# A change to a kernel

A Trainium2 kernel in raw Bass. Each change is traced through the code before it is run; then its result is given, and at the end why.

## The inputs

From the reference program:

~~~python
D_MODEL = 1024
BATCH = 1
SEQ = 512
DEPTH = 1
N_MEM = 256
GDN_HEADS = 8
GDN_DK = 128
GDN_DV = 128
GDN_KW = GDN_HEADS * GDN_DK
GDN_VW = GDN_HEADS * GDN_DV
SHORT_CONV = 4
CHUNK = 64
CONV_CH = D_MODEL
CONV_WIDTH = 31
XATTN_HEADS = 4
XATTN_HD = D_MODEL // XATTN_HEADS
D_FF = 2816
QKV_W = 2 * GDN_KW + GDN_VW
IN_SIZES = (QKV_W, GDN_VW, GDN_HEADS, GDN_HEADS, 2 * CONV_CH, 2 * D_MODEL)
IN_WIDTH = QKV_W + GDN_VW + 2 * GDN_HEADS + 2 * CONV_CH + 2 * D_MODEL
DN_ALPHA = (2 * DEPTH) ** 0.25
DN_BETA = (8 * DEPTH) ** -0.25
LN_EPS = 1e-5
RMS_EPS = 1e-6
_first_inputs = first_inputs
_narrow_inputs = first_inputs
HEAD_DIM = 64
RET_HEADS = 8
NSA_HEADS = 8
NSA_KV_HEADS = 2
NSA_GROUP = NSA_HEADS // NSA_KV_HEADS
D_RET = RET_HEADS * HEAD_DIM
D_NSA = NSA_HEADS * HEAD_DIM
D_MIX = D_RET + D_NSA
D_KV = NSA_KV_HEADS * HEAD_DIM
N_BRANCH = 3
RET_CHUNK = 128
ROPE_THETA = 10000.0
CMP_BLOCK = 32
CMP_STRIDE = 16
CMP_HIDDEN = 256
SLC_BLOCK = 64
SLC_TOPK = 16
EPS = 1e-6
def setup_inputs(seed=0):
    out = dict(first_inputs(seed))
    for name, value in second_inputs(seed + 1).items():
        if name != "x":
            out[name + "_2"] = value
    for name, value in third_inputs(seed + 2).items():
        if name != "x":
            out[name + "_3"] = value
    return out
def setup_inputs(seed=0):
    import zlib
    import numpy as np
    out = dict(_drawn_inputs(seed))
    spreads = {}
    factors = {'b_gate_3': 8.0}
    for name, (base, spread) in spreads.items():
        noise = np.random.default_rng([zlib.crc32(name.encode()), seed]).standard_normal(out[name].shape)
        drawn = base * np.exp(spread * noise) if base else spread * noise
        out[name] = __import__('jax').numpy.asarray(drawn.astype(out[name].dtype))
    for name, factor in factors.items():
        out[name] = (out[name] * factor).astype(out[name].dtype)
    return out
~~~

## The kernel

This version passes the check below. Parts that the changes do not touch are left out, as marked.

~~~python
import numpy as np
import concourse.bass as bass
from concourse import mybir
F32 = mybir.dt.float32
F32R = mybir.dt.float32r
ACT = mybir.ActivationFunctionType
ALU = mybir.AluOpType
AX = mybir.AxisListType
P = 128
T = 512
D = 1024
KC = D // P
NT = T // P
# ... lines 14 to 22 left out
CHUNK = 64
# ... lines 24 to 46 left out
FIRST_TILE, TILES = {}, {}
N_TILES = 0
for _name, _n in STREAM:
    FIRST_TILE[_name], TILES[_name] = N_TILES, _n
# ... lines 51 to 67 left out
class Signal:
    def __init__(self, sem):
        self.sem, self.base, self.pending, self.times = sem, 0, 0, 1
    def at(self, n):
        return n + self.base
    def n(self, by=1, times=1):
        self.pending += by * times
        return by
# ... lines 76 to 79 left out
        at = (nc.sbuf_base + 63) // 64 * 64
# ... lines 81 to 84 left out
        self.whi = place("weights_hi", [P, 2, 16, P], F32R, at + 2 * tile)
        self.wlo = place("weights_lo", [P, 2, 16, P], F32R, at + 4 * tile)
        at += 6 * tile
        self.xhi = place("x_hi", [P, KC, T], F32R, at)
        self.xlo = place("x_lo", [P, KC, T], F32R, at + KC * T * 4)
# ... lines 90 to 105 left out
        self.ps = nc.alloc_psum_tensor("psum", [P, 8, 512], F32)
    def s(self, name):
        if name not in self.signals:
            self.signals[name] = Signal(self.nc.alloc_semaphore(name))
        return self.signals[name]
# ... lines 111 to 120 left out
def span(names):
    names = [names] if isinstance(names, str) else names
    return FIRST_TILE[names[0]], sum(TILES[n] for n in names)
def tile_loop(eng, names, body, unroll=False, peeled=0):
    first, n = span(names)
    pairs = (n - peeled - 2) // 2
    done = peeled
    if pairs >= 2 and not unroll:
        with eng.Fori(0, pairs) as i:
            for j in range(2):
                g = first + peeled + j
                body(2 * i + (peeled + j), 2 * i + g, i + (g // 2 + 1), g % 2, pairs)
        done += 2 * pairs
    for t in range(done, n):
        g = first + t
        body(t, g, g // 2 + 1, g % 2, 1)
def stream_load(K, sp, name, between=None):
    raw_loaded, lo_ready = [K.s("raw_loaded_0"), K.s("raw_loaded_1")], K.s("lo_ready")
    def body(t, g, uses, slot, times):
        if between:
            between(sp, t)
        if isinstance(g, int) and g + 2 >= N_TILES:
            return
        sp.wait_ge(lo_ready.sem, g + 1)
        sp.dma_start(K.raw[:, slot, :, :], K.dram["stream"][bass.ds(g + 2, 1) if not isinstance(g, int)
                                                           else slice(g + 2, g + 3)].rearrange(
            "a p k n -> (a p) k n")).then_inc(raw_loaded[slot].sem, 16)
    tile_loop(sp, name, body, between is not None)
def split_hi(K, act, g, uses, slot, times):
    if isinstance(g, int) and g >= N_TILES:
        return
    act.wait_ge(K.s(f"raw_loaded_{slot}").sem, uses * 16)
    if not isinstance(g, int) or g >= 2:
        act.wait_ge(K.s("tile_done").sem, g - 1)
    K.nc.scalar.activation(K.whi[:, slot, :, :], K.raw[:, slot, :, :], ACT.Copy).then_inc(K.s("hi_ready").sem, 1)
def stream_split_lo(K, pool, name, after=None, ahead=False):
    def body(t, g, uses, slot, times):
        if after and t > 0:
            after(pool, t - 1)
        if isinstance(g, int) and g + 1 >= N_TILES:
            return
        pool.wait_ge(K.s("hi_ready").sem, g + 2)
        K.nc.gpsimd.tensor_tensor(K.wlo[:, 1 - slot, :, :], K.raw[:, 1 - slot, :, :],
                                  K.whi[:, 1 - slot, :, :].bitcast(F32),
                                  ALU.subtract).then_inc(K.s("lo_ready").sem, 1)
    if ahead == "half":
        split_lo_half(K, pool, span(name)[0] + 1, 1)
    tile_loop(pool, name, body, after is not None, int(bool(ahead)))
    if after:
        after(pool, span(name)[1] - 1)
def stream_act(K, act, name, evac=None, unroll=False, first=None, ahead=False):
    def body(t, g, uses, slot, times):
        if not (ahead and isinstance(t, int) and t == 0):
            split_hi(K, act, g + 1, uses + slot, 1 - slot, times)
        if first and isinstance(t, int) and t == 0:
            first()
        if evac:
            evac(t, g, slot, times)
    if ahead:
        body(0, span(name)[0], span(name)[0] // 2 + 1, span(name)[0] % 2, 1)
    tile_loop(act, name, body, unroll, int(bool(ahead)))
def stream_dve(K, dve, name, evac, unroll=False):
    tile_loop(dve, name, lambda t, g, uses, slot, times: evac(t, g, slot, times), unroll)
def three_products(K, out, whi, wlo, xhi, xlo, start, stop):
# ... lines 185 to 190 stand in the diff
    done = [K.s("first_done"), K.s("tile_done")]
    def body(t, g, uses, slot, times):
        pe.wait_ge(K.s("lo_ready").sem, g + 1)
        for j in range(2):
            pe.wait_ge(free[j].sem, free[j].at(t + (t0 - 1)))
            for k in range(KC):
                last = three_products(K, K.ps[:, 2 * slot + j, :n], K.whi[:, slot, 8 * j + k, :],
                                      K.wlo[:, slot, 8 * j + k, :], xhi[:, k, :n], xlo[:, k, :n],
                                      k == 0, k == KC - 1)
            last.then_inc(done[j].sem, 1)
            if mid and j == 0:
                mid(pe, t)
    if split:
        g = span(name)[0]
        slot = g % 2
        pe.wait_ge(K.s("lo_ready").sem, g + 1)
        for j in range(2):
            pe.wait_ge(free[j].sem, free[j].at(t0 - 1))
        for k in range(KC):
            if k == 0 and ready == "x_split":
                pe.wait_ge(K.s("x_hi_done").sem, K.s("x_hi_done").at(1))
                for j in range(2):
                    for n_, w in enumerate((K.whi, K.wlo)):
                        K.nc.tensor.matmul(K.ps[:, 2 * slot + j, :n], w[:, slot, 8 * j, :], xhi[:, 0, :n], start=n_ == 0, stop=False)
                pe.wait_ge(K.s(ready).sem, K.s(ready).at(1))
                for j in range(2):
                    K.nc.tensor.matmul(K.ps[:, 2 * slot + j, :n], K.whi[:, slot, 8 * j, :], xlo[:, 0, :n], start=False, stop=False)
                continue
            pe.wait_ge(K.s(ready).sem, K.s(ready).at(k + 1))
            for j in range(2):
                last = three_products(K, K.ps[:, 2 * slot + j, :n], K.whi[:, slot, 8 * j + k, :],
                                      K.wlo[:, slot, 8 * j + k, :], xhi[:, k, :n], xlo[:, k, :n],
                                      k == 0, k == KC - 1)
                if k == KC - 1:
                    last.then_inc(done[j].sem, 1)
    tile_loop(pe, name, body, peeled=peeled or int(split))
def wait_bank(K, eng, g, j):
    eng.wait_ge(K.s(("first_done", "tile_done")[j]).sem, g + 1)
def phase_start(K):
    nc, dram = K.nc, K.dram
    with nc.Block() as block:
        @block.sync
        def _(sp):
            for k, signal in ((0, K.s("reloaded")), (4, K.s("raw_loaded_0"))):
                sp.dma_start(K.raw[:, 0].rearrange("p (j k) n -> p j k n", k=KC)[:, :, k:k + 4, :],
                             dram["stream"][0].rearrange("p (j k) n -> p j k n", k=KC)[:, :, k:k + 4, :]).then_inc(signal.sem, signal.n(16) if k == 0 else 16)
# ... lines 237 to 242 left out
        def _(act):
            nc.scalar.nop().then_inc(K.s("bank_free_0").sem, K.s("bank_free_0").n(2))
        @block.vector
        def _(dve):
            nc.vector.nop().then_inc(K.s("bank_free_1").sem, K.s("bank_free_1").n(2))
    K.end_block()
class FirstSplit:
    def __init__(self, K):
        self.K = K
    def columns(self, tensor, k, n):
        return tensor[:, 0].rearrange("p (j k) n -> p j k n", k=KC)[:, :, k:k + n, :]
    def act(self, act):
        K, s = self.K, self.K.s
        act.wait_ge(s("reloaded").sem, s("reloaded").at(0))
        K.nc.scalar.activation(self.columns(K.whi, 0, 4), self.columns(K.raw, 0, 4), ACT.Copy).then_inc(s("half_hi").sem, s("half_hi").n())
        act.wait_ge(s("raw_loaded_0").sem, 16)
        K.nc.scalar.activation(self.columns(K.whi, 4, 4), self.columns(K.raw, 4, 4), ACT.Copy).then_inc(s("hi_ready").sem, 1)
        for c in range(2, KC):
# ... lines 261 to 264 left out
            K.nc.scalar.activation(K.xhi[:, c, :], K.A[:, c, :], ACT.Copy).then_inc(s("x_hi_act").sem, s("x_hi_act").n())
        split_hi(K, act, 1, 1, 1, 1)
    def pool(self, pool):
        K, s = self.K, self.K.s
        for k in range(0, KC, 2):
            pool.wait_ge((s("half_hi") if k < 4 else s("hi_ready")).sem, 1)
            K.nc.gpsimd.tensor_tensor(self.columns(K.wlo, k, 2), self.columns(K.raw, k, 2), self.columns(K.whi, k, 2).bitcast(F32),
                                      ALU.subtract).then_inc(s("norm_sum" if k < 6 else "lo_ready").sem, s("norm_sum").n() if k < 6 else 1)
    def dve(self, dve):
        dve.wait_ge(self.K.s("x_in_0").sem, 16)
        split_chunks(self.K, dve, 0, own=2)
    def pe(self, pe):
        K, s = self.K, self.K.s
        for j in range(2):
            pe.wait_ge(s(f"bank_free_{j}").sem, s(f"bank_free_{j}").at(-1))
        for k in range(KC):
            pe.wait_ge((s("half_hi") if k < 4 else s("hi_ready")).sem, 1)
            pe.wait_ge(s("x_split").sem, s("x_split").at(k + 1))
            for j in range(2):
                K.nc.tensor.matmul(K.ps[:, j, :], K.whi[:, 0, 8 * j + k, :], K.xhi[:, k, :], start=k == 0, stop=False)
                K.nc.tensor.matmul(K.ps[:, j, :], K.whi[:, 0, 8 * j + k, :], K.xlo[:, k, :], start=False, stop=False)
            pe.wait_ge(s("norm_sum" if k < 6 else "lo_ready").sem, k // 2 + 1 if k < 6 else 1)
            for j in range(2):
                last = K.nc.tensor.matmul(K.ps[:, j, :], K.wlo[:, 0, 8 * j + k, :], K.xhi[:, k, :], start=False, stop=k == KC - 1)
                if k == KC - 1:
                    last.then_inc(s(("first_done", "tile_done")[j]).sem, 1)
def split_ready(K, dve, c, unit, x, ready, n):
    hi, lo = x
    done, split = K.s("y_hi_done"), K.s("y_split")
    dve.wait_ge(ready.sem, ready.at(n))
    K.nc.vector.tensor_copy(hi[:, c, :], K.A[:, unit, :]).then_inc(done.sem, done.n())
    dve.wait_ge(done.sem, done.at(c + 1))
    K.nc.vector.tensor_tensor(lo[:, c, :], K.A[:, unit, :], hi[:, c, :].bitcast(F32), ALU.subtract).then_inc(
        split.sem, split.n())
def split_chunks(K, dve, unit, n=KC, width=T, x=None, own=KC):
    s, other = K.s("x_hi_done"), K.s("x_hi_act")
    xhi, xlo = x or (K.xhi, K.xlo)
    units = unit if isinstance(unit, list) else [unit + c for c in range(n)]
    for c in range(n + 1):
        if c < min(n, own):
            K.nc.vector.tensor_copy(xhi[:, c, :width], K.A[:, units[c], :width]).then_inc(s.sem, s.n())
        if c == 0:
            continue
        c -= 1
        if c < own:
            dve.wait_ge(s.sem, s.at(c + 1))
        else:
            dve.wait_ge(other.sem, other.at(c - own + 1))
        K.nc.vector.tensor_tensor(xlo[:, c, :width], K.A[:, units[c], :width],
                                  xhi[:, c, :width].bitcast(F32), ALU.subtract).then_inc(
            K.s("x_split").sem, K.s("x_split").n())
def cast_chunks(K, act, unit, own, width=T, x=None):
    s = K.s("x_hi_act")
    xhi, xlo = x or (K.xhi, K.xlo)
    units = unit if isinstance(unit, list) else [unit + c for c in range(KC)]
    for c in range(own, KC):
        K.nc.scalar.activation(xhi[:, c, :width], K.A[:, units[c], :width], ACT.Copy).then_inc(s.sem, s.n())
def phase_ffn_in(K, name, weight=0.5, norm=None):
    nc = K.nc
# ... lines 324 to 329 stand in the diff
            if isinstance(norm, FirstSplit):
                sp.dma_start(K.vecs[:, :], K.dram["vecs"]).then_inc(K.s("loaded").sem, 16)
                sp.dma_start(K.mats[:, :, :], K.dram["mats"]).then_inc(K.s("loaded").sem, 16)
                sp.dma_start(K.small[:, 0:320], K.dram["small"]).then_inc(K.s("loaded").sem, 16)
            stream_load(K, sp, name)
            if isinstance(norm, FirstSplit):
                sp.wait_ge(K.s("loaded").sem, 48)
        @block.gpsimd
        def _(pool):
            if norm:
                norm.pool(pool)
            stream_split_lo(K, pool, name, ahead=ahead)
        @block.tensor
# ... lines 343 to 357 stand in the diff
        def _(dve):
# ... lines 359 to 367 stand in the diff
                nc.vector.nop().then_inc(K.s("bank_free_1").sem, K.s("bank_free_1").n(1, times))
                at = bass.ds(t, 1) if not isinstance(t, int) else slice(t, t + 1)
                nc.vector.tensor_copy(K.hhi[:, at, :], h[:, slot:slot + 1, :]).then_inc(hhi_ready.sem, hhi_ready.n(1, times))
# ... lines 371 to 377 stand in the diff
    first, n = FIRST_TILE[name], TILES[name]
    whole = n - 4
    norm = ShiftNorm(K, first + n - 1, lambda eng, c: eng.wait_ge(s("sum_taken").sem, s("sum_taken").at(c + 1)),
                     K.pair[:, 0:8, :], K.pair[:, 8:12, :], 0, whole)
    with nc.Block() as block:
        @block.sync
        def _(sp):
            stream_load(K, sp, name)
        @block.gpsimd
        def _(pool):
            stream_split_lo(K, pool, name, after=norm.pool_tile)
            norm.pool_last(pool)
        @block.scalar
        def _(act):
            stream_act(K, act, name, lambda t, g, slot, times: norm.act_tile(act, t), True)
            norm.act_last(act)
        @block.tensor
        def _(pe):
            def by_features(t, g, uses, slot, times):
                pe.wait_ge(K.s("lo_ready").sem, g + 1)
                for j in range(2):
                    f = bass.ds(2 * t + j, 1) if not isinstance(t, int) else slice(2 * t + j, 2 * t + j + 1)
                    for m in range(KC):
                        last = three_products(K, K.ps[:, m:m + 1, :], K.whi[:, slot, 8 * j + m, :],
                                              K.wlo[:, slot, 8 * j + m, :], K.hhi[:, f, :], K.hlo[:, f, :],
                                              isinstance(t, int) and t == 0 and j == 0, False)
                    last.then_inc(K.s(("first_done", "tile_done")[j]).sem, 1)
            def by_chunk(q, g, slot):
                pe.wait_ge(K.s("lo_ready").sem, g + 1)
                for j in range(2):
                    for k in range(8):
                        f = 2 * whole + k
                        last = three_products(K, K.ps[:, 2 * q + j, :], K.whi[:, slot, 8 * j + k, :], K.wlo[:, slot, 8 * j + k, :],
                                              K.hhi[:, f, :], K.hlo[:, f, :], False, k == 7)
                    last.then_inc(K.s(("first_done", "tile_done")[j]).sem, 1)
                    if j == 0:
                        norm.pe_mid(pe, q)
            by_features(0, first, 0, first % 2, 1)
            loops = (whole - 1) // 2
            with pe.Fori(0, loops) as i:
                for j in range(2):
                    by_features(2 * i + (1 + j), 2 * i + (first + 1 + j), 0, (first + 1 + j) % 2, loops)
            for t in range(1 + 2 * loops, whole):
                by_features(t, first + t, 0, (first + t) % 2, 1)
            for q in range(4):
                by_chunk(q, first + whole + q, (first + whole + q) % 2)
            norm.pe_last(pe)
        @block.vector
        def _(dve):
            for m in range(KC):
                wait_bank(K, dve, first + whole + m // 2, m % 2)
                norm.dve_ahead(dve, m)
                nc.vector.scalar_tensor_tensor(K.A[:, m, :], K.A[:, m, :], ALPHA, K.ps[:, m, :], ALU.mult,
                                               ALU.add).then_inc(s("sum_taken").sem, s("sum_taken").n())
# ... lines 432 to 434 left out
class ShiftNorm:
    MEAN, VAR, FACTOR, EARLY = 4, 5, 7, 2
    def __init__(self, K, last, wait_chunk, squares, scratch, shift_bank, t0=0, alpha=ALPHA):
        self.K, self.last, self.wait_chunk, self.squares, self.t0, self.alpha = K, last, wait_chunk, squares, t0, alpha
# ... lines 439 to 442 left out
    def centre(self, c, scale):
        s = self.K.s("centred")
        self.K.nc.vector.scalar_tensor_tensor(self.chunk(c), self.shift, -2.0 / scale, self.chunk(c), ALU.mult, ALU.add).then_inc(s.sem, s.n())
# ... lines 446 to 454 left out
    def dve_chunk(self, dve, c):
        K, s, v = self.K, self.K.s, self.K.nc.vector
# ... lines 457 to 459 left out
        if c == 1:
            self.wait_chunk(dve, 0)
            v.tensor_tensor(self.total, self.chunk(0), self.chunk(1), ALU.add).then_inc(s("shift_sum").sem, s("shift_sum").n())
        elif c < 4:
            dve.wait_ge(s("shift_sum").sem, s("shift_sum").at(c - 1))
            v.tensor_tensor(self.total, self.total, self.chunk(c), ALU.add).then_inc(s("shift_sum").sem, s("shift_sum").n())
# ... lines 466 to 469 left out
        if c in (5, 6):
# ... lines 471 to 473 left out
            v.tensor_tensor(self.moved, self.chunk(4) if c == 5 else self.moved, self.chunk(c), ALU.add).then_inc(
                s("moved_sum").sem, s("moved_sum").n())
    def dve_last(self, dve):
        K, s, v = self.K, self.K.s, self.K.nc.vector
# ... lines 478 to 488 left out
        K, s = self.K, self.K.s
# ... lines 490 to 494 left out
        K, s, mm = self.K, self.K.s, self.K.nc.tensor.matmul
# ... lines 496 to 520 left out
        K, s = self.K, self.K.s
# ... lines 522 to 524 left out
    def add_squares(self, pool, chunks):
        s = self.K.s
        for c in chunks:
# ... lines 528 to 530 left out
            self.K.nc.gpsimd.tensor_tensor(self.total_sq, self.squares[:, 0, :] if c == 1 else self.total_sq, self.squares[:, c, :],
                                           ALU.add).then_inc(s("square_sum").sem, s("square_sum").n())
# ... lines 533 to 539 left out
def split_hi_half(K, act, g, half):
    if g >= N_TILES:
        return
    slot, rows = g % 2, slice(8 * half, 8 * half + 8)
    if not half:
        act.wait_ge(K.s(f"raw_loaded_{slot}").sem, (g // 2 + 1) * 16)
        act.wait_ge(K.s("tile_done").sem, g - 1)
    ins = K.nc.scalar.activation(K.whi[:, slot, rows, :], K.raw[:, slot, rows, :], ACT.Copy)
    if half:
        ins.then_inc(K.s("hi_ready").sem, 1)
def hi_ahead(K, act, name):
    for half in range(2):
        split_hi_half(K, act, FIRST_TILE[name] + 1, half)
def lo_ahead(K, pool, name):
    for half in range(2):
        split_lo_half(K, pool, FIRST_TILE[name] + 1, half)
def split_lo_half(K, pool, g, half):
    if g >= N_TILES:
        return
    slot, rows = g % 2, slice(8 * half, 8 * half + 8)
    pool.wait_ge(K.s("hi_ready").sem, g + 1)
    ins = K.nc.gpsimd.tensor_tensor(K.wlo[:, slot, rows, :], K.raw[:, slot, rows, :], K.whi[:, slot, rows, :].bitcast(F32),
                                    ALU.subtract)
    if half:
        ins.then_inc(K.s("lo_ready").sem, 1)
class ShiftedAffine:
    def __init__(self, K, g, b, split=True, hi="x_hi_done", done="x_split"):
        self.hi, self.done = hi, done
        self.K, self.g, self.b, self.split = K, g, b, split
    def act(self, act, chunks=range(KC)):
        K, s = self.K, self.K.s
        for c in chunks:
            act.wait_ge(s("scaled").sem, s("scaled").at(c + 1))
            x, kw = K.A[:, c, :], {"bias": K.vec(self.b, c), "scale": K.vec(self.g, c)}
            if self.split:
                K.nc.scalar.activation(K.xhi[:, c, :], x, ACT.Identity, **kw).then_inc(s(self.hi).sem, s(self.hi).n())
            K.nc.scalar.activation(x, x, ACT.Identity, **kw).then_inc(s("normed").sem, s("normed").n())
    def dve(self, dve, same_block=False):
        K, s, v, early = self.K, self.K.s, self.K.nc.vector, ShiftNorm.EARLY
# ... lines 579 to 590 left out
    def pool(self, pool, chunks=range(KC)):
        K, s = self.K, self.K.s
        for c in chunks:
            pool.wait_ge(s(self.hi).sem, s(self.hi).at(c + 1))
            pool.wait_ge(s("normed").sem, s("normed").at(c + 1))
            K.nc.gpsimd.tensor_tensor(K.xlo[:, c, :], K.A[:, c, :], K.xhi[:, c, :].bitcast(F32), ALU.subtract).then_inc(
                s(self.done).sem, s(self.done).n())
class ConvNorm:
    MEAN, VAR, SHIFT, FACTOR = 4, 5, 6, 7
# ... lines 600 to 602 left out
        self.K = K
# ... lines 604 to 613 left out
        K, s, mm = self.K, self.K.s, self.K.nc.tensor.matmul
# ... lines 615 to 636 left out
        K, s = self.K, self.K.s
# ... lines 638 to 647 left out
        K, s = self.K, self.K.s
# ... lines 649 to 660 left out
    def act_gate(self, act):
        K, s = self.K, self.K.s
        g = FIRST_TILE["conv_out"] + 1
        act.wait_ge(s(f"raw_loaded_{g % 2}").sem, (g // 2 + 1) * 16)
        act.wait_ge(s("first_done").sem, g - 1)
        K.nc.scalar.activation(K.whi[:, g % 2, 0:8, :], K.raw[:, g % 2, 0:8, :], ACT.Copy).then_inc(
# ... lines 667 to 677 left out
    def add(self, pool, total, first, other, signal, c):
# ... lines 679 to 681 left out
        self.K.nc.gpsimd.tensor_tensor(total, first if c == 1 else total, other, ALU.add).then_inc(s.sem, s.n())
# ... lines 683 to 691 left out
        K, s = self.K, self.K.s
# ... lines 693 to 706 left out
        K, s, v = self.K, self.K.s, self.K.nc.vector
# ... lines 708 to 724 left out
def split_one(K, dve, c, unit, ready, n):
    dve.wait_ge(ready.sem, ready.at(n))
    K.nc.vector.tensor_copy(K.xhi[:, c, :], K.A[:, unit, :]).then_inc(K.s("x_hi_done").sem, K.s("x_hi_done").n())
def split_lows(K, pool, first_unit, also=None):
    for c in range(KC):
# ... lines 730 to 732 left out
        K.nc.gpsimd.tensor_tensor(K.xlo[:, c, :], K.A[:, first_unit + c, :], K.xhi[:, c, :].bitcast(F32),
                                  ALU.subtract).then_inc(K.s("x_split").sem, K.s("x_split").n())
class Affine:
    def __init__(self, K, src, g, b, func=ACT.Identity, split=True):
        self.K, self.src, self.g, self.b, self.func, self.split = K, src, g, b, func, split
    def act(self, act):
        K, s = self.K, self.K.s
        for c in range(KC):
# ... lines 741 to 743 left out
            K.nc.scalar.activation(K.xhi[:, c, :], x, self.func, bias=K.vec(self.b, c), scale=K.vec(self.g, c)).then_inc(
# ... lines 745 to 750 left out
        K, s = self.K, self.K.s
# ... lines 752 to 757 left out
def phase_stream(K, label, names, pe=None, act=None, dve=None, load=None, load_next=None, pe_last=None, presplit=None, presplit_to=None, width=T,
                 norm=None, beside=None, shift=None, ahead=False, between=None):
    with K.nc.Block() as block:
# ... lines 761 to 789 left out
        def _(act_):
            if norm:
                norm.act(act_)
            def evac(t, g, slot, times):
                if act:
                    act(act_, t, g, slot)
                if shift:
                    shift.act_tile(act_, t)
# ... lines 798 to 821 left out
def phase_glu(K):
    nc, s = K.nc, K.s
    sg = K.A[:, 48:50, :]
    def act(act, t, g, slot):
# ... lines 826 to 831 left out
        nc.scalar.activation(sg[:, slot, :], K.ps[:, 2 * slot + 1, :], ACT.Sigmoid).then_inc(s("sigmoid").sem, s("sigmoid").n())
    def dve(dve, t, g, slot):
# ... lines 834 to 838 left out
        nc.vector.nop().then_inc(*free_bank(K, 0))
        nc.vector.nop().then_inc(*free_bank(K, 1))
# ... lines 841 to 850 left out
def phase_projections(K):
# ... lines 852 to 854 left out
    norm = ConvNorm(K)
# ... lines 856 to 882 left out
    done, kept, squared = s("long_done"), s("long_kept"), s("squared")
# ... lines 884 to 898 left out
    def long_conv():
        latest = {}
        for n, (c, back) in enumerate(tap_order()):
            w, acc = K.vec("conv_w", 8 * (CONV_WIDTH - 1 - back) + c), accumulator(c)
            if back == 0:
# ... lines 904 to 907 left out
                if c < norm.AFTER:
                    ins = nc.vector.tensor_scalar(acc, K.A[:, 8 + c, :], w, K.vec("conv_b", c), ALU.mult, ALU.add)
                else:
                    nc.vector.wait_ge(s("shift_kept").sem, s("shift_kept").at(2))
                    ins = nc.vector.scalar_tensor_tensor(acc, K.A[:, 8 + c, :], w, K.ps[:, norm.SHIFT, :], ALU.mult, ALU.subtract)
            else:
                nc.vector.wait_ge(done.sem, done.at(latest[c]))
                ins = nc.vector.scalar_tensor_tensor(acc[:, back:], K.A[:, 8 + c, :T - back], w, acc[:, back:], ALU.mult, ALU.add)
            ins.then_inc(done.sem, done.n())
            latest[c] = n + 1
            yield
    def copy_conv(act, taps):
        while copy_conv.next < KC and order.index((copy_conv.next, CONV_WIDTH - 1)) < taps:
            c = copy_conv.next
            act.wait_ge(done.sem, done.at(order.index((c, CONV_WIDTH - 1)) + 1))
# ... lines 923 to 929 left out
    def dve(dve, t, g, slot):
        if t == 0:
            GdnGates(K).take(dve)
        if t < 12:
            short = s("short_done")
            for j in range(2):
# ... lines 936 to 940 left out
                for tap in range(SHORT_CONV - 1, -1, -1):
# ... lines 942 to 945 left out
                    else:
                        dve.wait_ge(short.sem, short.at(4 * c + back))
                        nc.vector.scalar_tensor_tensor(acc[:, back:], bank[:, :T - back], w, acc[:, back:],
                                                       ALU.mult, ALU.add).then_inc(short.sem, short.n())
                dve.wait_ge(short.sem, short.at(4 * c + 4))
                nc.vector.nop().then_inc(*free_bank(K, j))
        else:
            for j in range(2):
# ... lines 954 to 956 left out
                nc.vector.nop().then_inc(*free_bank(K, j))
# ... lines 958 to 960 left out
def phase_conv_out(K):
# ... lines 962 to 967 left out
    def dve(dve, t, g, slot):
        if t == 0:
            dve.wait_ge(s("reloaded").sem, s("reloaded").at(16))
        for j in range(2):
            c = 2 * t + j
            wait_bank(K, dve, g, j)
            nc.vector.scalar_tensor_tensor(K.A[:, 8 + c, :], K.ps[:, 2 * slot + j, :], K.vec("b_conv_out", c),
                                           K.A[:, c, :], ALU.add, ALU.mult).then_inc(*free_bank(K, j))
# ... lines 976 to 979 left out
class GdnGates:
    def __init__(self, K):
        self.K, self.by_token, self.a_in, self.b_in = K, K.ps[:, 6, 0:64], K.ps[:, 4, 0:32], K.ps[:, 4, 32:64]
    def f(self, at, n=32):
# ... lines 984 to 988 left out
    def link(self, dve, ins, n):
        step = self.K.s("gates_dve")
        ins.then_inc(step.sem, step.n())
        dve.wait_ge(step.sem, step.at(n))
    def take(self, dve):
        K = self.K
        K.nc.vector.tensor_copy(self.f(AB, 64), self.by_token).then_inc(K.s("ab_copied").sem, K.s("ab_copied").n())
    def pe_start(self, pe):
        K, s = self.K, self.K.s
# ... lines 998 to 1007 left out
        K, f, by_head, link, v = self.K, self.f, self.by_head, self.link, self.K.nc.vector
# ... lines 1009 to 1019 left out
        K, f, link, v = self.K, self.f, self.link, self.K.nc.vector
# ... lines 1021 to 1027 left out
    def act_first(self, act):
        K, f, a = self.K, self.f, self.K.nc.scalar
        done, dve_done = K.s("gates_act"), K.s("gates_dve")
        act.wait_ge(dve_done.sem, dve_done.at(3))
        a.activation(f(T1 + 32), f(T1 + 32), ACT.Exp).then_inc(done.sem, done.n())
        act.wait_ge(done.sem, done.at(1))
        a.activation(f(T1 + 64), f(T1 + 32), ACT.Ln, bias=K.eps(1.0)).then_inc(done.sem, done.n())
        a.activation(f(T1 + 96, 4), K.vec("a_log", 0, 4), ACT.Exp).then_inc(done.sem, done.n())
        a.activation(f(BETA), self.b_in, ACT.Sigmoid).then_inc(done.sem, done.n())
    def act_last(self, act):
        K, f, a = self.K, self.f, self.K.nc.scalar
        done, dve_done = K.s("gates_act"), K.s("gates_dve")
        act.wait_ge(dve_done.sem, dve_done.at(7))
        a.activation(f(BG), f(GC), ACT.Exp).then_inc(done.sem, done.n())
        act.wait_ge(dve_done.sem, dve_done.at(8))
        a.activation(f(KD), f(KD), ACT.Exp).then_inc(done.sem, done.n())
    def pe_last(self, pe):
        K = self.K
# ... lines 1046 to 1049 left out
def phase_head_norm(K, label, items, scratch, eps=RMS_EPS, after=None, store=False, source=None):
# ... lines 1051 to 1111 left out
def phase_gdn_matrices(K):
# ... lines 1113 to 1118 left out
    with nc.Block() as block:
# ... lines 1120 to 1133 left out
        def _(dve):
            def masked(h):
                dve.wait_ge(s("mat_sum").sem, s("mat_sum").at(h + 1))
                nc.vector.tensor_tensor(tiles_of(w(DEC, h)), tiles_of(K.ps[:, 4 * (h % 2), :]), over_tiles(K.mat("chunk_neg")),
                                        ALU.add).then_inc(s("mat_dec").sem, s("mat_dec").n())
# ... lines 1139 to 1339 left out
def phase_gdn_scan(K):
# ... lines 1341 to 1351 left out
    def half(x, side):
        at = P * (items[x][0] % NT) + CHUNK * side
        return slice(at, at + CHUNK)
# ... lines 1355 to 1357 left out
        at = 2 * P * k + P * side
# ... lines 1359 to 1362 left out
    TURNED = [0, 1, 4, 5, 6, 7]
    with nc.Block() as blk:
        @blk.vector
        def _(dve):
            nc.vector.memset(W[:, 4:6, :], 0.0).then_inc(s("scan_zero").sem, s("scan_zero").n())
            def correct(x):
# ... lines 1369 to 1373 left out
                nc.vector.tensor_tensor(W[:, g, 0:2 * P].rearrange("p (k n) -> p k n", n=P), values,
                                        K.ps[:, g, 0:2 * P].rearrange("p (k n) -> p k n", n=P),
                                        ALU.add).then_inc(s("scan_vc").sem, s("scan_vc").n())
            correct(0)
            for x, (n, g) in enumerate(items):
# ... lines 1379 to 1381 left out
                nc.vector.tensor_tensor(by_head(state(n + 1, g)), by_head(W[:, 2 + g, :]), kv, ALU.add).then_inc(
# ... lines 1383 to 1386 left out
            for y, u in enumerate(finish):
                heads, tokens = u - u % 2, slice(NT * CHUNK * (u % 2), NT * CHUNK * (u % 2) + NT * CHUNK)
                dve.wait_ge(s("scan_turned").sem, s("scan_turned").at(y + 1))
                turned = K.ps[:, TURNED[y % 6], :].rearrange("p (i s c) -> p s i c", s=2, c=CHUNK)
# ... lines 1391 to 1396 left out
        def _(pool):
            pool.wait_ge(s("scan_zero").sem, s("scan_zero").at(1))
            for x, (n, g) in enumerate(items):
                if x >= 2:
                    pool.wait_ge(s("scan_state").sem, s("scan_state").at(x - 1))
                gate = last_gate[:, 2 * g:2 * g + 2, n // NT, n % NT, :].unsqueeze(3).broadcast_to([P, 2, 2, P])
                nc.gpsimd.tensor_tensor(by_head(W[:, 2 + g, :]), by_head(state(n, g)), gate, ALU.mult).then_inc(
# ... lines 1404 to 1476 left out
def phase_mix_memory(K):
# ... lines 1478 to 1481 left out
    memory = K.mem_hi, K.mem_lo
    norm = ShiftedAffine(K, "ln2_g", "ln2_b", hi="q_hi_done", done="q_split")
    shift = ShiftNorm(K, FIRST_TILE["mix_out"] + 3, lambda eng, c: eng.wait_ge(s(f"bank_free_{c % 2}").sem, s(f"bank_free_{c % 2}").at(c // 2 + 5)),
# ... lines 1485 to 1533 left out
    def dve(dve, t, g, slot):
        if t == 0:
            dve.wait_ge(s("reloaded").sem, s("reloaded").at(16))
            dve.wait_ge(s("x_split").sem, s("x_split").at(KC))
# ... lines 1538 to 1543 left out
        for j in range(2):
            wait_bank(K, dve, g, j)
            if t >= 4:
                c = 2 * (t - 4) + j
                shift.dve_ahead(dve, c)
                nc.vector.scalar_tensor_tensor(K.A[:, c, :], K.A[:, c, :], ALPHA, K.ps[:, 2 * slot + j, :], ALU.mult,
                                               ALU.add).then_inc(*free_bank(K, j))
# ... lines 1551 to 1558 left out
            nc.vector.tensor_tensor(K.A[:, 8 + c, :], K.A[:, 8 + c, :], K.A[:, 16 + c, :], ALU.add).then_inc(
# ... lines 1560 to 1583 left out
def phase_xo(K):
    nc, s = K.nc, K.s
    shift = ShiftNorm(K, FIRST_TILE["xo"] + 3, lambda eng, c: eng.wait_ge(s(f"bank_free_{c % 2}").sem, s(f"bank_free_{c % 2}").at(c // 2 + 1)),
                      K.A[:, 16:24, :], K.A[:, 24:28, :], 6)
    def dve(dve, t, g, slot):
        for j in range(2):
# ... lines 1590 to 1592 left out
            nc.vector.scalar_tensor_tensor(K.A[:, c, :], K.A[:, c, :], ALPHA, K.ps[:, 2 * slot + j, :], ALU.mult,
                                           ALU.add).then_inc(*free_bank(K, j))
# ... lines 1595 to 1606 left out
def stream_pe_tokens(K, pe, names, n_tok=NT, t0=0, x=None):
    xhi, xlo = x or (K.xhi, K.xlo)
    free = [K.s("bank_free_0"), K.s("bank_free_1")]
    done = [K.s("first_done"), K.s("tile_done")]
    def body(t, g, uses, slot, times):
        pe.wait_ge(K.s("lo_ready").sem, g + 1)
        whi = K.whi[:, slot, :, :].rearrange("p (j k) n -> p k j n", k=KC)
        wlo = K.wlo[:, slot, :, :].rearrange("p (j k) n -> p k j n", k=KC)
        for j in range(2):
            pe.wait_ge(free[j].sem, free[j].at(t + (t0 - 1)))
            for b in range(n_tok // 2):
                tok = slice(P * (n_tok // 2 * j + b), P * (n_tok // 2 * j + b) + P)
                out = K.ps[:, 2 * slot + j, 256 * b:256 * b + 256].rearrange("p (j n) -> p j n", n=P)
                for k in range(KC):
                    hi, lo = xhi[:, k, tok], xlo[:, k, tok]
                    K.nc.tensor.matmul(out, hi, whi[:, k], start=k == 0, stop=False)
                    K.nc.tensor.matmul(out, hi, wlo[:, k], start=False, stop=False)
                    last = K.nc.tensor.matmul(out, lo, whi[:, k], start=False, stop=k == KC - 1)
            last.then_inc(done[j].sem, 1)
    tile_loop(pe, names, body)
NMAX, SUMS, RSUM = 704, 708, 712
def phase_attention(K, label, heads, p_unit, pt_unit, load=None):
# ... lines 1629 to 1638 left out
    def turned(y, mt):
# ... lines 1640 to 1647 left out
    with nc.Block() as block:
# ... lines 1649 to 1653 left out
        def _(pe):
# ... lines 1655 to 1671 left out
            def product(y):
# ... lines 1673 to 1679 left out
                for o, (rows, _) in enumerate(head["out"]):
                    for m, w in bl:
                        first = P * m if br(y)["causal"] else 0
# ... lines 1683 to 1696 left out
        def _(dve):
            def before(x):
# ... lines 1699 to 1701 left out
                if br(y)["bias"]:
# ... lines 1703 to 1706 left out
                    nc.vector.tensor_tensor(out, out, bias, ALU.add).then_inc(s("att_bias").sem, s("att_bias").n())
# ... lines 1708 to 1710 left out
            def after(x):
# ... lines 1712 to 1717 left out
                if br(y)["gate"]:
                    nc.vector.tensor_tensor(col(RSUM, x), col(RSUM, x), br(y)["gate"](i), ALU.mult).then_inc(step.sem, step.n())
# ... lines 1720 to 1783 left out
class FillTiles:
    BANK = 7
    STEPS = 2
    def __init__(self, K, name, slots, take_half, gate_half=None, gate_after=2, next_name=None):
        self.next_name = next_name
        self.K, self.name, self.take_half, self.gate_half = K, name, take_half, gate_half
        self.first, self.halves = FIRST_TILE[name], 2 * TILES[name]
# ... lines 1791 to 1801 left out
        K, s = self.K, self.K.s
        for piece, slot in enumerate(self.slots):
# ... lines 1804 to 1809 left out
                    pe.wait_ge(s("lo_ready").sem, g + 1)
# ... lines 1811 to 1816 left out
                last.then_inc(s(("first_done", "tile_done")[j]).sem, 1)
    def take(self, act, x):
        K, s = self.K, self.K.s
# ... lines 1820 to 1829 left out
    def gate(self, dve, x):
# ... lines 1831 to 1836 left out
def phase_attention_pairs(K, label, pairs, p_unit, pt_unit, load=None, fill=None, x_back=False, whole_units=None):
# ... lines 1838 to 1875 left out
        at = p_unit[1] + 2 * (x % 3)
        return p_unit[0][:, at:at + 2, :]
    def turned(x):
        if is_whole(x):
            return A[:, whole_units[items[x][0] % 2]:whole_units[items[x][0] % 2] + 2, :]
        at = pt_unit[1][x % 2]
# ... lines 1882 to 2011 left out
                    then(nc.vector.tensor_tensor(pair, pair, br(x)["gate"], ALU.mult))
# ... lines 2013 to 2019 left out
                    nc.vector.tensor_tensor(cols(PRSUM, x), cols(PRSUM, x), br(x)["gate"](i), ALU.mult).then_inc(step.sem, step.n())
# ... lines 2021 to 2032 left out
                    last = nc.vector.tensor_tensor(out, bank, pairs[c]["times"], ALU.mult)
# ... lines 2034 to 2092 left out
def copy_evac(K, unit_of, scale=1.0, func=ACT.Copy, bias=None):
# ... lines 2094 to 2152 left out
        self.K, self.items, self.sq, self.rstd, self.bank = K, items, sq, rstd, bank
    def act(self, act):
        K, s, a, n = self.K, self.K.s, self.K.nc.scalar, len(self.items)
# ... lines 2156 to 2169 left out
        K, s = self.K, self.K.s
# ... lines 2171 to 2176 left out
        K, s = self.K, self.K.s
# ... lines 2178 to 2181 left out
def phase_rope(K, label, chunks, matrix, cos, sin, scratch, load=None, rows=P, copies=None, norms=None):
# ... lines 2183 to 2255 left out
        self.K = K
    def act(self, act):
        K, s = self.K, self.K.s
# ... lines 2259 to 2262 left out
        K, s = self.K, self.K.s
# ... lines 2264 to 2316 left out
    at = 0
# ... lines 2318 to 2332 left out
        at = (W2K, W2V)[kind] + HD * m
        return K.small[:, at:at + HD]
    def hid(kind, m, g):
        at = HID + 128 * kind + 64 * m + 32 * g
# ... lines 2337 to 2497 left out
def block2(K):
# ... lines 2499 to 2514 left out
    def gate(b, c):
# ... lines 2516 to 2603 left out
            pe.wait_ge(K.s("lo_ready").sem, g + 1)
# ... lines 2605 to 2610 left out
                        pe.wait_ge(K.s("x_split").sem, K.s("x_split").at(c + 1))
# ... lines 2612 to 2614 left out
                    last.then_inc(K.s(("first_done", "tile_done")[m // 2]).sem, 1)
# ... lines 2616 to 2619 left out
            dve.wait_ge(s("x_split").sem, s("x_split").at(KC))
# ... lines 2621 to 2720 left out
    K = Kernel(nc, dram)
# ... lines 2722 to 2730 left out
    last = ShiftedAffine(K, "ln2_g_3", "ln2_b_3", split=False)
# ... lines 2732 to 2813 left out
    for name, half, off, group in (("rope64", 32, 0, 64), ("rope32", 8, 0, 16)):
# ... lines 2815 to 2889 left out
~~~

## The check

Each version is built for the chip and then run in the instruction-level simulator with its race detector on. The run must end, and the outputs must be finite and agree with the reference within bounds. A version can fail by a data race, a semaphore race, a deadlock, NaN or inf, wrong values, a read of memory that it has not written, or a refusal by the build. The simulator fills memory that was never written with NaN and refuses most reads of bytes that still belong to an earlier tile.

## Change 1, to the kernel above

~~~diff
--- before.py
+++ after.py
@@ -185,6 +185,39 @@
     K.nc.tensor.matmul(out, whi, xhi, start=start, stop=False)
     K.nc.tensor.matmul(out, whi, xlo, start=False, stop=False)
     return K.nc.tensor.matmul(out, wlo, xhi, start=False, stop=stop)
+UPPER = {0: (5, 6), 1: (4, 7)}
+ROWS = (slice(0, P // 2), slice(P // 2, P))
+def three_products_by_rows(K, lower, upper, whi, wlo, xhi, xlo, start, stop):
+    for w, x, first, last in ((whi, xhi, start, False), (whi, xlo, False, False), (wlo, xhi, False, stop)):
+        for out, rows in ((lower, ROWS[0]), (upper, ROWS[1])):
+            ins = K.nc.tensor.matmul(out, w[rows], x[rows], start=first, stop=last)
+    return ins
+def pair_pe(K, pe, name, t0=0, split=False, turned=0):
+    free = [K.s("bank_free_0"), K.s("bank_free_1")]
+    done = [K.s("first_done"), K.s("tile_done")]
+    def half(slot, j, k):
+        return three_products_by_rows(K, K.ps[:, 2 * slot + j, :], K.ps[:, UPPER[slot ^ turned][j], :], K.whi[:, slot, 8 * j + k, :],
+                                      K.wlo[:, slot, 8 * j + k, :], K.xhi[:, k, :], K.xlo[:, k, :], k == 0, k == KC - 1)
+    def body(t, g, uses, slot, times):
+        pe.wait_ge(K.s("lo_ready").sem, g + 1)
+        for j in range(2):
+            pe.wait_ge(free[j].sem, free[j].at(t + (t0 - 1)))
+            for k in range(KC):
+                last = half(slot, j, k)
+            last.then_inc(done[j].sem, 1)
+    if split:
+        g = span(name)[0]
+        slot = g % 2
+        pe.wait_ge(K.s("lo_ready").sem, g + 1)
+        for j in range(2):
+            pe.wait_ge(free[j].sem, free[j].at(t0 - 1))
+        for k in range(KC):
+            pe.wait_ge(K.s("x_split").sem, K.s("x_split").at(k + 1))
+            for j in range(2):
+                last = half(slot, j, k)
+                if k == KC - 1:
+                    last.then_inc(done[j].sem, 1)
+    tile_loop(pe, name, body, peeled=1)
 def stream_pe(K, pe, name, n=T, t0=0, split=False, x=None, ready="x_split", mid=None, peeled=0):
     xhi, xlo = x or (K.xhi, K.xlo)
     free = [K.s("bank_free_0"), K.s("bank_free_1")]
@@ -324,6 +357,9 @@
     ahead = "half" if isinstance(norm, ShiftedAffine) else False
     silu, h_ready, hhi_ready = K.s("silu_ready"), K.s("h_ready"), K.s("h_hi_ready")
     sg, h = K.A[:, 52:54, :], K.A[:, 54:56, :]
+    turned = FIRST_TILE[name] % 2
+    first_tile = isinstance(norm, FirstSplit)
+    gate_sum, gate_moved, up_moved, up_sum = K.s("gate_sum"), K.s("gate_moved"), K.s("up_moved"), K.s("up_sum")
     with nc.Block() as block:
         @block.sync
         def _(sp):
@@ -343,15 +379,15 @@
         def _(pe):
             if isinstance(norm, FirstSplit):
                 norm.pe(pe)
-                stream_pe(K, pe, name, peeled=1)
+                pair_pe(K, pe, name, turned=turned)
             else:
-                stream_pe(K, pe, name, split=norm is not None)
+                pair_pe(K, pe, name, split=True, turned=turned)
         @block.scalar
         def _(act):
             if norm:
                 norm.act(act)
             def evac(t, g, slot, times):
-                wait_bank(K, act, g, 0)
+                act.wait_ge(gate_sum.sem, gate_sum.at(t + 1))
                 nc.scalar.activation(sg[:, slot, :], K.ps[:, 2 * slot, :], ACT.Silu).then_inc(silu.sem, silu.n(1, times))
             stream_act(K, act, name, evac, ahead=ahead or isinstance(norm, FirstSplit))
         @block.vector
@@ -359,9 +395,24 @@
             if norm:
                 norm.dve(dve)
             def evac(t, g, slot, times):
+                whole = first_tile and isinstance(t, int) and t == 0
+                gate, up = (K.ps[:, 2 * slot + j, :] for j in range(2))
+                gate_upper, up_upper = (K.ps[:, UPPER[slot ^ turned][j], :] for j in range(2))
+                wait_bank(K, dve, g, 0)
+                if whole:
+                    nc.vector.nop().then_inc(gate_sum.sem, gate_sum.n(1, times))
+                else:
+                    nc.vector.tensor_copy(sg[:, slot, :], gate_upper).then_inc(gate_moved.sem, gate_moved.n(1, times))
+                    dve.wait_ge(gate_moved.sem, gate_moved.at(t + (0 if first_tile else 1)))
+                    nc.vector.tensor_tensor(gate, gate, sg[:, slot, :], ALU.add).then_inc(gate_sum.sem, gate_sum.n(1, times))
                 wait_bank(K, dve, g, 1)
+                if not whole:
+                    nc.vector.tensor_copy(h[:, slot, :], up_upper).then_inc(up_moved.sem, up_moved.n(1, times))
+                    dve.wait_ge(up_moved.sem, up_moved.at(t + (0 if first_tile else 1)))
+                    nc.vector.tensor_tensor(up, up, h[:, slot, :], ALU.add).then_inc(up_sum.sem, up_sum.n(1, times))
+                    dve.wait_ge(up_sum.sem, up_sum.at(t + (0 if first_tile else 1)))
                 dve.wait_ge(silu.sem, silu.at(t + 1))
-                nc.vector.scalar_tensor_tensor(h[:, slot, :], sg[:, slot, :], weight, K.ps[:, 2 * slot + 1, :],
+                nc.vector.scalar_tensor_tensor(h[:, slot, :], sg[:, slot, :], weight, up,
                                                ALU.mult, ALU.mult).then_inc(h_ready.sem, h_ready.n(1, times))
                 dve.wait_ge(h_ready.sem, h_ready.at(t + 1))
                 nc.vector.nop().then_inc(K.s("bank_free_0").sem, K.s("bank_free_0").n(1, times))
@@ -371,7 +422,8 @@
                 dve.wait_ge(hhi_ready.sem, hhi_ready.at(t + 1))
                 nc.vector.tensor_tensor(K.hlo[:, at, :], h[:, slot:slot + 1, :], K.hhi[:, at, :].bitcast(F32),
                                         ALU.subtract)
-            stream_dve(K, dve, name, evac)
+            evac(0, FIRST_TILE[name], FIRST_TILE[name] % 2, 1)
+            tile_loop(dve, name, lambda t, g, uses, slot, times: evac(t, g, slot, times), peeled=1)
     K.end_block()
 def phase_ffn_out(K, name):
     nc, s = K.nc, K.s
~~~

### Trace

1. The diff in order.
   - It adds `UPPER`, `ROWS` and `three_products_by_rows`: each K=128 product becomes two K=64 matmuls, rows 0:64 into a lower bank and rows 64:128 into an upper bank.
   - It adds `pair_pe`: lower banks 2*slot+j, upper banks `UPPER[slot ^ turned][j]` from {5,6} or {4,7}, with waits on `lo_ready`, `bank_free_j`, `x_split`.
   - `phase_ffn_in` gets `turned`, `first_tile` and four semaphores: `gate_sum`, `gate_moved`, `up_moved`, `up_sum`.
   - The PE calls change to `pair_pe`, with `split=True` outside FirstSplit.
   - ACT waits on `gate_sum` instead of the bank.
   - DVE copies each upper bank into `sg` or `h`, adds it into the lower PSUM bank, then does the old product from `up`.
   - The DVE loop gets an explicit tile 0 and `peeled=1`.

2. Matmul legality and bank sharing. Operands are `w[rows]`, `x[rows]`, both starting at partition 0 or 64, legal row positions in the Trainium skill's TensorE page. The output is [128, 512] fp32, one bank. Could two row tiles write one bank at once? For slot 0, turned 0, j=0: lower goes to bank 0, upper to bank 5. For j=1: 1 and 6. For slot 1: 2 with 4, 3 with 7. Every bank receives only one row group inside a tile, in both the `body` order and the interleaved `split` order. With turned 1, slot 1 gets 5,6 and slot 0 gets 4,7; still disjoint. The FirstSplit tile 0 writes banks 0 and 1 with full rows, and those banks are next written at t=2, behind the free wait.

3. Accumulation flags. At k=0 `start` is true only on the `whi*xhi` term, once for lower and once for upper. Each bank holds exactly one group over the full 512 columns, so clearing its written bits harms no other group. Terms k=1..7 add. `stop` is on the last `wlo*xhi` of k=7. The sum of the two banks is the original three-product sum over 128 rows.

4. Completion. `last.then_inc(done[j].sem, 1)` sits on the upper matmul only. Is the lower matmul just before it covered? The Trainium skill (TensorE page) states that matmuls start and end in program order, concurrent tiles included, and that one increment on the last is sound. Covered.

5. Bank reuse. The start phase gives each `bank_free` 2, and tile t waits `at(t-1)`, meaning releases of tiles 0..t-2. Tile 2 waits for base+1, the release of tile 0. At that release DVE has passed `silu` and `h_ready` and, except in FirstSplit's tile 0, which skips the moves, `gate_moved`, `up_moved` and `up_sum`. The copies out of upper banks, the adds, ACT's Silu read and the product read are all complete. So the four banks of the slot are free together. Tile t+1 uses the other two lower and the other two upper banks. No overlap at t=1, at t=10 or at t=21.

6. DVE against PE and ACT within a tile. After `first_done` = g+1, DVE touches banks 5 and 0 while PE works on 1 and 6. ACT reads bank 0 only after `gate_sum.at(t+1)`, which the add carries; DVE then moves to banks 6 and 1. ACT and DVE never share a bank at that time. Closed for both parities.

7. DVE operands. `tensor_tensor(gate, gate, sg[:, slot, :], ALU.add)` has one PSUM input, one SBUF input and an fp32 PSUM output: legal. The copy to `sg` is followed by a wait on `gate_moved` before the add reads it. The same holds for `h` and `up_moved`, and `up_sum` is waited before `up` is read by the product.

8. Scratch reuse in `sg`. DVE writes `sg[slot]` at t; the last reader was the product of t-2, awaited through `h_ready`. ACT overwrites it with the Silu only after `gate_sum`, when the add has read it. For `h[slot]`, the hi copy of t-2 is awaited through `hhi_ready`. The `hlo` subtract of t-2 carries no increment, so the suspicion is a write over a pending read. Both are on the strict FIFO VectorE, the subtract comes a whole tile earlier, and the `gate_moved` increment that DVE waits for before it writes `h[slot]` sits on a later VectorE instruction, so that wait covers the subtract. The product of t then writes `h` after the add has finished reading it.

9. Counts. `UPPER` and `slot` are Python ints inside the Fori. Taking 22 tiles (2816/128), `peeled=1` gives pairs = (22-1-2)//2 = 9, done = 19, leaving 19, 20, 21.
   - Increments of `gate_sum`: 1 + 2*9 + 3 = 22; ACT waits t+1, last 22.
   - FirstSplit: tile 0 skips the moves, so `gate_moved` after tile t is t, and the wait is `at(t + 0)`. Tile 1 waits 1, tile 21 waits 21.
   - Other phase: tile t waits t+1 after t+1 increments.
   
   `whole` is true only for the explicit `evac(0, ...)`. There the `nop` increments `gate_sum` behind the `first_done` wait, which guards finished matmuls, so ACT is ordered after them.

10. Banks 4 to 7 at entry. `ShiftNorm` names MEAN=4, VAR=5, FACTOR=7 and xo passes shift bank 6. `ShiftedAffine.dve` runs inside the FFN block, and its reading lines are left out. With `slot ^ turned` = 0 the first tile writes 5 and 6 only. Tile 1 writes 4 and 7, and PE has by then waited `x_split.at(8)`, which follows all eight `scaled`. So MEAN and FACTOR reads per chunk end first. A late read of bank 5 or 6 there cannot be excluded or shown from the printed lines. Earlier phases are separated by the block end, on which `phase_ffn_out` also relies: it starts all eight banks with no free wait.

11. `split=True` also for a call with `norm=None`. The calls are left out; a call without a norm would wait for `x_split` increments nobody makes. The old code passed `norm is not None`, and no printed call lacks one. For a norm that signals `x_split`, the new waits k+1 = 1..8 are met by its eight increments.

12. Weighing. No fault stands. The riskiest new access is the first tile's write of banks 5 and 6 beside the norm's hidden PSUM reads; the `turned` choice together with `x_split.at(k + 1)` keeps banks 4 and 7 untouched until those reads end. The remaining doubt is banks 5 and 6 and the builder's handling of float32r row tiles. The forecast is a pass.

Verdict before the run: it passes the check (chance of passing: 82 in 100).

### Result

The version passed the check. It also gave the right result on a Trainium2 chip.

## Why change 1 passed

A near version read memory that it had not written, or went out of bounds:

~~~text
RuntimeError: Attempt to read data for psum tensor psum (id: 1) accessed memory that's uninitialized
~~~

From that version to this one:

~~~diff
--- before.py
+++ after.py
@@ -423,5 +423,6 @@
                 nc.vector.tensor_tensor(K.hlo[:, at, :], h[:, slot:slot + 1, :], K.hhi[:, at, :].bitcast(F32),
                                         ALU.subtract)
-            stream_dve(K, dve, name, evac)
+            evac(0, FIRST_TILE[name], FIRST_TILE[name] % 2, 1)
+            tile_loop(dve, name, lambda t, g, uses, slot, times: evac(t, g, slot, times), peeled=1)
     K.end_block()
 def phase_ffn_out(K, name):
~~~

The place most easily broken is tile 0 of the `FirstSplit` phase. `norm.pe(pe)` writes full-row products into banks 0 and 1 only. The upper banks `UPPER[0]` = (5, 6) get their first matmuls at tile 2, and `pair_pe` starts at tile 1 through `peeled=1`. DVE must therefore skip the upper-bank copies for tile 0. It does so through `whole = first_tile and isinstance(t, int) and t == 0`, which is true only when `t` is a Python int.

The near version called `stream_dve(K, dve, name, evac)`, which peels nothing. With 22 tiles that gives (22-2)//2 = 10 pairs, so the first trip runs inside `Fori`. There `t` is a loop expression and `whole` is False. DVE then executes `nc.vector.tensor_copy(sg[:, slot, :], gate_upper)` on a bank that no matmul had written. The message names only tensor `psum` and uninitialized memory; the pair is likely this copy and bank 5. The explicit `evac(0, ...)` makes `t` an int, and `tile_loop(..., peeled=1)` starts at 1.

The deciding rule, that the simulator refuses a read of unwritten PSUM, comes from the message and the check. That the bank is unwritten comes from the code. Row-tile safety also holds: each bank receives one row group inside a tile, so no two row tiles access one bank at the same time, which the Trainium skill's PSUM page rules out.

The trace in hindsight. The forecast was right. Step 9 comes closest: it notes that `whole` holds only for the explicit `evac(0, ...)` and recounts 9 pairs, then tiles 19, 20 and 21. It never says that upper banks 5 and 6 are unwritten at that tile, so the risk is counted but not closed as a read of unwritten memory. Step 12 ranks the norm's hidden PSUM reads as riskiest instead. Steps 10 and 11 rest on left-out lines: the norm's late reads of banks 5 and 6, and the calls with their norms. The passing run and the chip result show no fault there in this version, and the build accepted the float32r row tiles.

To carry over. When a loop body chooses a first-trip exception with `isinstance(t, int)`, check that the first trip is really peeled out of the hardware loop, and that every PSUM bank read on that trip has had a writer.
